# A change to a kernel

A Trainium2 kernel in raw Bass. Each change is traced through the code before it is run; then its result is given, and at the end why.

## The inputs

From the reference program:

~~~python
D_MODEL = 2048
BATCH = 1
SEQ = 256
DEPTH = 1
DEC_BATCH = 8
DEC_SEQ = 1
PAST_LEN = 2048
PAGE_SIZE = 128
POOL_WIDTH = D_MODEL // 2
POOL_WINDOWS = (2, 4, 8, 16)
N_POOL_GROUPS = len(POOL_WINDOWS)
POOL_GROUP = POOL_WIDTH // N_POOL_GROUPS
POOL_HIST = max(POOL_WINDOWS) - 1
CONV_WIDTH = D_MODEL // 2
CONV_K = 3
CONV_HIST = CONV_K - 1
D_FF = 4 * D_MODEL
IN_WIDTH = POOL_WIDTH + 3 * CONV_WIDTH + 2 * D_MODEL
N_ADA = 6
ALPHA = (2 * DEPTH) ** 0.25
BETA = (8 * DEPTH) ** -0.25
LN_EPS = 1e-5
kernel_name = "gated_pool_shortconv_deepnorm_adaln_step"
_drawn_inputs = setup_inputs
def setup_inputs(seed: int = 0) -> dict:
    key = jax.random.key(seed)
    ks = jax.random.split(key, 32)
    f32 = jnp.float32
    def nrm(k, shape, s):
        return jax.random.normal(k, shape, f32) * s
    d = {}
    d["x_prompt"] = nrm(ks[0], (BATCH, SEQ, D_MODEL), 1.0)
    d["x_sample"] = nrm(ks[1], (DEC_BATCH, DEC_SEQ, D_MODEL), 1.0)
    d["state_pool"] = nrm(ks[2], (DEPTH, DEC_BATCH, POOL_HIST, POOL_WIDTH), 1.0)
    d["state_conv"] = nrm(ks[3], (DEPTH, DEC_BATCH, CONV_HIST, CONV_WIDTH), 1.0)
    d["c_prompt"] = nrm(ks[4], (BATCH, D_MODEL), 1.0)
    d["c_sample"] = nrm(ks[5], (DEC_BATCH, D_MODEL), 1.0)
    d["w_ada"] = nrm(ks[6], (DEPTH, D_MODEL, N_ADA * D_MODEL), 0.3 * D_MODEL ** -0.5)
    d["b_ada"] = nrm(ks[7], (DEPTH, N_ADA * D_MODEL), 0.02)
    d["w_in"] = nrm(ks[8], (DEPTH, D_MODEL, IN_WIDTH), D_MODEL ** -0.5)
    d["pool_grp_w"] = nrm(ks[9], (DEPTH, N_POOL_GROUPS, POOL_GROUP, POOL_GROUP), POOL_GROUP ** -0.5)
    d["pool_scale"] = 1.0 + nrm(ks[10], (DEPTH, POOL_WIDTH), 0.1)
    d["conv_w"] = nrm(ks[11], (DEPTH, CONV_K, CONV_WIDTH), CONV_K ** -0.5)
    d["w_pool_up"] = nrm(ks[12], (DEPTH, POOL_WIDTH, D_MODEL), POOL_WIDTH ** -0.5)
    d["w_conv_up"] = nrm(ks[13], (DEPTH, CONV_WIDTH, D_MODEL), CONV_WIDTH ** -0.5)
    d["w_o"] = nrm(ks[14], (DEPTH, D_MODEL, D_MODEL), BETA * D_MODEL ** -0.5)
    d["ln1_g"] = 1.0 + nrm(ks[15], (DEPTH, D_MODEL), 0.05)
    d["ln1_b"] = nrm(ks[16], (DEPTH, D_MODEL), 0.02)
    d["w_ff1"] = nrm(ks[17], (DEPTH, D_MODEL, D_FF), D_MODEL ** -0.5)
    d["b_ff1"] = nrm(ks[18], (DEPTH, D_FF), 0.02)
    d["w_ff2"] = nrm(ks[19], (DEPTH, D_FF, D_MODEL), BETA * D_FF ** -0.5)
    d["b_ff2"] = nrm(ks[20], (DEPTH, D_MODEL), 0.02)
    d["ln2_g"] = 1.0 + nrm(ks[21], (DEPTH, D_MODEL), 0.05)
    d["ln2_b"] = nrm(ks[22], (DEPTH, D_MODEL), 0.02)
    return d
def setup_inputs(seed=0):
    import zlib
    import numpy as np
    out = dict(_drawn_inputs(seed))
    spreads = {}
    factors = {'pool_scale': 7.652, 'ln1_b': 2.88, 'b_ff1': 8.0, 'b_ff2': 8.0, 'ln2_b': 2.831}
    for name, (base, spread) in spreads.items():
        noise = np.random.default_rng([zlib.crc32(name.encode()), seed]).standard_normal(out[name].shape)
        drawn = base * np.exp(spread * noise) if base else spread * noise
        out[name] = __import__('jax').numpy.asarray(drawn.astype(out[name].dtype))
    for name, factor in factors.items():
        out[name] = (out[name] * factor).astype(out[name].dtype)
    return out
~~~

## The kernel

This version passes the check below. Parts that the changes do not touch are left out, as marked.

~~~python
from contextlib import ExitStack
import concourse.bass as bass
from concourse import mybir
F32 = mybir.dt.float32
F32R = mybir.dt.float32r
ALU = mybir.AluOpType
ACT = mybir.ActivationFunctionType
ds = bass.ds
P = 128
D = 2048
PROMPT = 256
NS = 8
TOK = PROMPT + NS
SEQS = 1 + NS
NT = D // P
PT = NT // 2
POOL_W = (2, 4, 8, 16)
HIST = max(POOL_W) - 1
CH = 2
# ... lines 20 to 23 left out
KC = 4
UC = 512
MT = UC // P
US = KC * UC
RAW = 4
HL = 2
BANKS = 4
AR = 2
ADA_UNITS = D // P // KC
GW = 512
PAIRS = 4
HU = 7
HW = 2 * UC
# ... lines 37 to 39 left out
U_WO = U_UP + 16
U_FF = U_WO + 16
T_GRP = 4 * U_GRP
T_UP = T_GRP + PT
# ... lines 44 to 56 stand in the diff
V_BADA, V_BFF2, V_G2 = 128, 224, 240
V_B2 = 256
V_ALL = 272
VECTORS = ((V_BFF1, 4 * NT, "b_ff1"), (V_PSCALE, PT, "pool_scale"), (V_CONV, TAPS * PT, "conv_w"),
# ... lines 61 to 66 stand in the diff
GAP_FIRST, GAP_NEXT = 2, (4, 3, 3)
U2_ALL = KC + 3
LN_D = 3 + MT
C_ID, C_SEL = 0, 128
C_FIX = C_SEL + GROUP * SEQS
# ... lines 72 to 77 left out
def build_layer(nc, a, o):
    with ExitStack() as ctx:
# ... lines 80 to 91 left out
        ada_raw = sb("ada_raw", [P, AR, US])
# ... lines 93 to 104 left out
        ada = sb("ada", [P, 6 * NT, SEQS])
        c_t = sb("c_t", [P, NT, C_AT + 32])
        ada_row = sb("ada_row", [P, UC])
        cst = sb("cst", [P, C_ALL])
        hist_sum = sb("hist_sum", [P, PT, NS])
        hist_conv = sb("hist_conv", [P, PT, NS * CH])
        small = sb("small", [P, MT, NS])
        ident = cst[:, C_ID:C_ID + P]
# ... lines 113 to 118 left out
        first_ada = [[eight_tiles(PB, 8 * u) for u in range(ADA_UNITS)],
# ... lines 120 to 124 left out
        seq_tmp = G[:, 2 * NT - 1, 0:NT * SEQS].rearrange("p (t s) -> p t s", t=NT)
        res_bias = G[:, NT + 10, 0:NT * SEQS].rearrange("p (t s) -> p t s", t=NT)
        res_scale = G[:, NT + 10, NT * SEQS:NT * SEQS + NT]
        alpha_b = G[:, NT + 10, NT * (SEQS + 1):NT * (SEQS + 1) + NT]
        pair, sum_x = Uf[:, 8:10, :], Uf[:, 10:12, :]
        early_sum, last_sum, off_sq, guess, var = (Uf[:, 16 + i, :] for i in range(5))
        banks = ctx.enter_context(nc.psum_tensor("main", [P, BANKS, 512], F32))
        bank = [banks[:, i, :] for i in range(BANKS)]
# ... lines 133 to 137 left out
        ada_landed = [sem(f"ada_landed{i}") for i in range(AR)]
        first_landed = [sem(f"first_landed{i}") for i in range(2 * ADA_UNITS)]
# ... lines 140 to 152 left out
        ada_ready = sem("ada_ready")
# ... lines 154 to 156 left out
        x_psum, x_ready = sem("x_psum"), sem("x_ready")
# ... lines 158 to 172 left out
        state_out, stage_out, y_out = sem("state_out"), sem("stage_out"), sem("y_out")
        def rows(w):
            return w.rearrange("(u c p) n -> u p c n", c=KC, p=P)
        w_ada, w_in, w_pu, w_cu, w_o, w_ff1, w_ff2 = (
            rows(a[n][0]) for n in ("w_ada", "w_in", "w_pool_up", "w_conv_up", "w_o", "w_ff1", "w_ff2"))
        w_grp = a["pool_grp_w"][0].rearrange("g (c p) n -> g p c n", p=P)
        ada_u = slots
        w_half = a["w_in"][0].rearrange("(h c p) n -> h p c n", c=2, p=P)
# ... lines 181 to 185 left out
        y_bank = bank + [ps_ada, ps_adat, ps_a, ps_b]
# ... lines 187 to 203 left out
        def gap_used(k):
            return AR + (A_WO - 2) * ADA_UNITS + k + 1
# ... lines 206 to 209 left out
        def half_cols(n):
            return slice(n % HU * HW, n % HU * HW + HW)
# ... lines 212 to 215 left out
        def _(sp):
            def load_main(s, n, src, size=US):
                sp.wait_ge(unit_split, slot_free(n))
                chunks = size // src.shape[-1]
                dst = raw[:, s, 0:size].rearrange("p (c n) -> p c n", c=chunks)
                sp.dma_start(dst, src).then_inc(raw_landed[s], 16)
            def load_ada(b, u, col):
                s = u % AR
                sp.wait_ge(ada_used, slot_free(ADA_UNITS * (b - 2) + u))
                sp.dma_start(ada_u[:, s], w_ada[u][:, :, ds(col, UC)]).then_inc(ada_landed[s], 16)
            def load_pair(b, j, col):
                for u in range(j + 1 - AR, j + 1):
                    load_ada(b, u, col)
            def load_first(b, u):
                for h, tile in enumerate((SH1, SC1)):
                    col = (tile + 2 * b) * P
                    sp.dma_start(first_ada[b][u][:, :, h * 2 * P:(h + 1) * 2 * P],
                                 w_ada[u][:, :, col:col + 2 * P]).then_inc(first_landed[ADA_UNITS * b + u], 16)
            def load_in(n):
                if n < 2 * HU:
                    load_main(n % RAW, n, w_half[n // HU][:, :, half_cols(n)])
                else:
                    load_main(n % RAW, n, w_in[0][:, :, n * UC:(n + 1) * UC])
            sp.dma_start(raw[0:SEQS - NS, 3, :], a["c_prompt"]).then_inc(c_landed, 16)
            sp.dma_start(raw[SEQS - NS:SEQS, 3, :], a["c_sample"]).then_inc(c_landed, 16)
            sp.dma_start(cst[:, :], a["cst"]).then_inc(c_landed, 16)
            xp = a["x_prompt"][0].rearrange("(t p) n -> t p n", p=P)
            sp.dma_start(x_sample, a["x_sample"][:, 0, :]).then_inc(x_landed, 16)
# ... lines 244 to 273 stand in the diff
                    n0 = sp.snap(q * 16 + i * 4)
                    for j in range(4):
# ... lines 276 to 298 stand in the diff
                elif k < 2:
                    sp.wait_ge(ada_used, gap_used(-1))
                elif k < GAP_HELD:
                    sp.wait_ge(part_done, done(U_WO - 1))
                else:
                    sp.wait_ge(part_done, done(U_FF - 1))
                col = (GA2 + 4 + k // ADA_UNITS * 4) * P
                sp.dma_start(gap_slot[k], w_ada[k % ADA_UNITS][:, :, col:col + UC]).then_inc(gap_landed[k], 16)
            def load_ff1(q, i, j):
                load_main(j, q * 32 + i * 4 + U_FF + j, w_ff1[j][:, :, ds((q * 4 + i) * UC, UC)])
            def load_ff2(q):
                with sp.Fori(0, 4) as i:
# ... lines 311 to 324 stand in the diff
            for k in range(GAP_HELD, GAP_ADA - 2):
                load_gap(k)
            load_ff1(0, 1, 0)
            for k in range(GAP_ADA - 2, GAP_ADA):
                load_gap(k)
            for j in range(1, 4):
                load_ff1(0, 1, j)
            with sp.Fori(2, 4) as i:
# ... lines 333 to 335 left out
            with sp.Fori(1, 4) as q:
                with sp.Fori(0, 4) as i:
# ... lines 338 to 341 left out
            for c, t in ((0, 0), (0, 1), (1, 0), (1, 1), (0, 2), (1, 2), (2, 0), (2, 1), (2, 2), (3, 0), (3, 1), (3, 2)):
                cols = slice(c * UC, (c + 1) * UC)
                wait_y_copied(sp, c, t)
                if t < 2:
                    sp.dma_start(yp[t][:, cols], raw[:, t, cols]).then_inc(y_out, 16)
                else:
                    sp.dma_start(o["y_sample"][:, 0, cols], raw[0:NS, t, cols]).then_inc(y_out, 16)
            sp.wait_ge(y_out, 12 * 16)
        @block.gpsimd
        def _(pool):
            nc.gpsimd.memset(c_t[:, :, :], 0.0).then_inc(zeroed, 1)
            pool.dma_start(hist[0:NS * HIST, 0:PT * P],
# ... lines 354 to 363 stand in the diff
            pool.wait_ge(hist_ready, 1)
            pool.wait_ge(z_ready, 1)
            def window(dst, src, first, step):
                g_tt(dst[:, first:PT, step:PROMPT], src[:, first:PT, step:PROMPT],
# ... lines 368 to 375 left out
            for g, s in enumerate(sums):
# ... lines 377 to 381 left out
            for g, s in enumerate(sums):
                g_ts(A8[:, 2 * g:2 * g + 2, :], s, 1.0 / POOL_W[g], None, ALU.mult)
            pool.drain()
            g_tt(A8, A8, z8, ALU.subtract)
            pool.drain()
            g_cp(U[:, POOL_HI:POOL_HI + PT, :], A8)
# ... lines 388 to 393 stand in the diff
                             (o["new_conv_prompt"][0][0], vs[V_AT:V_AT + CH]),
                             (o["new_conv_sample"][0][:, CH - 1, :], vs[V_AT + CH:V_AT + CH + NS])):
                pool.dma_start(dst, src[:, 0:PT * P]).then_inc(stage_out, 16)
            pool.wait_ge(state_out, 2 * 16)
            pool.wait_ge(stage_out, 4 * 16)
            pool.wait_ge(part_done, done(U_WO - 1))
            nc.gpsimd.memset(sum_x, 0.0).then_inc(sum_zeroed, 1)
# ... lines 401 to 407 stand in the diff
            g_tt(sh2, sh2, seq_tmp, ALU.add)
            g_tt(sc2, sc2, per_seq(V_G1), ALU.mult)
            pool.drain().then_inc(u2_coef, 1)
            pool.wait_ge(ada_ready, G_ALL)
# ... lines 412 to 415 left out
            g_tt(res_bias, res_bias, alpha_b.unsqueeze(2).to_broadcast([P, NT, SEQS]), ALU.add)
# ... lines 417 to 423 left out
            g_tt(xs, xs, res_bias[:, :, 1:SEQS], ALU.add)
# ... lines 425 to 433 left out
        def _(act):
# ... lines 435 to 438 left out
            def load_rows(at, rows_, name):
                c, r = divmod(at, P)
# ... lines 441 to 446 left out
            def copy_row(g, b):
                if isinstance(b, int) and b < 2:
                    act.wait_ge(first_rows, b + 1)
                else:
                    act.wait_ge(ada_used, (b - 1) * ADA_UNITS + AR)
                if isinstance(b, int) and b == 0:
                    act.wait_ge(vec_psum, 1)
                else:
                    act.wait_ge(adat_ready, g)
                nc.scalar.copy(ada_row[:, :], ps_ada[:, :]).then_inc(row_copied, 1)
            def copy_x(tiles):
                for t in tiles:
                    act.wait_ge(x_psum, t + 1)
                    src = bank[t] if t < KC else x_bank[t % 2]
# ... lines 461 to 464 left out
                    r.then_inc(x_ready, 1)
            def half_u(h):
                act.wait_ge(ada_ready, h + 1)
                for t in (2 * h, 2 * h + 1):
                    nc.scalar.activation(Uf[:, KC + t, 0:PROMPT], X[:, t, 0:PROMPT], ACT.Identity,
                                         bias=ada[:, SH1 + t, 0:1], scale=ada[:, SC1 + t, 0:1])
# ... lines 471 to 473 left out
            def half_of(w, h):
                return w[:, 0, :].rearrange("p (c n) -> p c n", c=2)[:, :, h * UC:(h + 1) * UC]
# ... lines 476 to 479 left out
            copy_row(0, 0)
# ... lines 481 to 483 left out
            for n in range(N_IN):
                hi_part((n + 1) % RAW, (n + 1) // RAW, n + 1)
                if n == 5:
                    copy_row(1, 1)
                if n == 6:
# ... lines 489 to 495 stand in the diff
                    for e in range(2):
                        b = act.snap(q * 4 + h * 2 + e)
                        n0 = act.snap(q * 16 + h * 8 + 4 * e)
                        for j in range(4):
                            if j == 3 and e == 1:
                                copy_row(q * 2 + h + 1, b)
# ... lines 502 to 504 left out
            for i in range(3):
                for j in range(4):
                    if j == 3 and i == 1:
                        copy_row(G_LAST, A_LAST + 1)
                    hi_part((j + 1) % RAW, i + 12 + (j + 1) // 4, i * 4 + 48 + (j + 1))
            def sigmoid(t, n, count):
                act.wait_ge(gates_ready, count)
                return nc.scalar.activation(G[:, t:t + n, :], G[:, t:t + n, :], ACT.Sigmoid)
            for j in range(4):
                if j == 3:
                    copy_row(G_LAST + 1, A_LAST + 3)
# ... lines 516 to 518 left out
            sigmoid(28, 4, 5).then_inc(sig_ready, 1)
            for j in range(1, 4):
                hi_part((j + 1) % RAW, 16 + (j + 1) // 4, U_GRP + j + 1, GW if j < 3 else US)
            act.wait_ge(state_psum, 1)
# ... lines 523 to 542 stand in the diff
                                     ACT.Square).then_inc(ln_sq, 1)
            def last_squares(l):
                act.wait_ge(u2_coef, 1)
                nc.scalar.activation(hist_sum[:, 0, 0:1], ones[:, 0:1], ACT.Sqrt)
# ... lines 547 to 565 left out
            def scale_u2(t):
                nc.scalar.activation(Uf[:, t + t // 4 * 4 + 4, 0:PROMPT], G[:, t, 0:PROMPT], ACT.Identity,
                                     bias=ada[:, SH2 + t, 0:1], scale=ada[:, SC2 + t, 0:1])
# ... lines 569 to 587 left out
            def ff_quarter(q, first=False, last=False):
                for i in range(4):
                    for j in range(4):
# ... lines 591 to 594 left out
                        if first and i == 0 and j == 1:
                            copy_row(G_WO, A_WO + 2)
# ... lines 597 to 606 left out
            with act.Fori(1, 3) as q:
# ... lines 608 to 617 left out
            for c, t in by_act:
# ... lines 619 to 621 left out
                nc.scalar.copy(raw[0:n, t, c * UC:(c + 1) * UC], y_bank[k % len(y_bank)][0:n, :]).then_inc(y_by_act, 1)
        @block.vector
        def _(dve):
# ... lines 625 to 630 left out
            def take_ada(g, *tiles):
                dve.wait_ge(adat_ready, g + 1)
                w = len(tiles) * SEQS
                src = ps_adat[:, 0:MT * w].rearrange("p (t s) -> p t s", t=MT)
                for k, tile in enumerate(tiles):
                    at = w - SEQS * (k + 1)
                    bias = vec[:, ds(tile + V_BADA, MT)].unsqueeze(2).to_broadcast([P, MT, SEQS])
                    r = tt(ada[:, ds(tile, MT), :], src[:, :, at:at + SEQS], bias, ALU.add)
                r.then_inc(ada_ready, 1)
# ... lines 640 to 644 left out
            def make_u(q):
                dve.drain()
                for k in range(KC):
                    t = q * KC + k
                    ts(Uf[:, ds(q * 8 + KC + k, 1), 0:PROMPT], X[:, ds(t, 1), 0:PROMPT],
                       ada[:, ds(t + SC1, 1), 0:1].rearrange("p a b -> p (a b)"),
                       ada[:, ds(t + SH1, 1), 0:1].rearrange("p a b -> p (a b)"), ALU.mult, ALU.add)
                t = q * KC
                lo4 = ds(q * 8 + KC, KC)
                s = Uf[:, lo4, PROMPT:TOK]
                tt(s, X[:, ds(t, KC), PROMPT:TOK], ada[:, ds(t + SC1, KC), 1:SEQS], ALU.mult)
                dve.drain()
                tt(s, s, ada[:, ds(t + SH1, KC), 1:SEQS], ALU.add)
            def split_u(q):
                hi4, lo4 = ds(q * 8, KC), ds(q * 8 + KC, KC)
# ... lines 660 to 664 left out
            cp(c_t[:, :, C_AT:C_AT + SEQS], ps_adat[:, 0:NT * SEQS].rearrange("p (t s) -> p t s", t=NT)).then_inc(c_t_ready, 1)
# ... lines 666 to 668 left out
            for t in (SC1, SC2):
# ... lines 670 to 674 left out
            hc = ps_b[:, PT * NS:PT * NS * 3].rearrange("p (t s k) -> p t s k", t=PT, k=CH)
            hd = hist_conv[:, :, :].rearrange("p t (k s) -> p t k s", k=CH)
            for k in range(CH):
# ... lines 678 to 681 left out
            def lo_piece(n, p):
# ... lines 683 to 686 left out
                if n < 2 * HU:
# ... lines 688 to 690 left out
                else:
                    cols = slice(p * UC, (p + 1) * UC)
                    lo, r, hi = w_lo[:, n % HL, cols], raw[:, n % RAW, cols], w_hi[:, n % HL, cols]
                r = tt(lo, r, hi.bitcast(F32), ALU.subtract)
                if n < 2 * HU:
# ... lines 696 to 698 left out
            def take_half(h):
                dve.wait_ge(adat_ready, h + 1)
                src = ps_adat[:, 0:MT * SEQS].rearrange("p (t s) -> p t s", t=MT)
                for k, tile in enumerate((SH1 + 2 * h, SC1 + 2 * h)):
                    bias = vec[:, V_BADA + tile:V_BADA + tile + 2].unsqueeze(2).to_broadcast([P, 2, SEQS])
                    r = tt(ada[:, tile:tile + 2, :], src[:, 2 * k:2 * k + 2, :], bias, ALU.add)
                r.then_inc(ada_ready, 1)
# ... lines 706 to 708 left out
                tt(s2, X[:, x2, PROMPT:TOK], ada[:, SC1 + 2 * h:SC1 + 2 * h + 2, 1:SEQS], ALU.mult)
                dve.drain()
                tt(s2, s2, ada[:, SH1 + 2 * h:SH1 + 2 * h + 2, 1:SEQS], ALU.add).then_inc(u_samples, 1)
# ... lines 712 to 715 left out
            dve.wait_ge(x_ready, KC)
# ... lines 717 to 721 left out
            def half_block(n):
                for p in range(PAIRS):
                    t = n % HU * 8 + 2 * p
# ... lines 725 to 727 left out
                    if n < HU:
# ... lines 729 to 735 left out
                    if n == HU - 1 and p == 0:
                        take_half(1)
                    if n == HU - 1 and p == 2:
# ... lines 739 to 772 left out
            def in_block(q, i, steady=True, first=0):
                for j in range(first, 4):
                    last = q == 3 and i == 3 and j == 3 if isinstance(q, int) else False
                    lo_part((j + 1) % RAW, q * 16 + 4 * i + j + 1, GW if last else US)
                    for m in range(MT):
# ... lines 778 to 780 left out
                        if first:
                            cp(dst, bank[m][:, 0:TOK]).then_inc(psum_free, 1)
                        else:
                            tt(dst, bank[m][:, 0:TOK], dst, ALU.add).then_inc(psum_free, 1)
# ... lines 785 to 787 left out
                        split_u(q + 1)
                    if not steady and not first:
                        if 4 * i + j >= 11:
                            dve.drain().then_inc(gates_ready, 1)
# ... lines 792 to 800 stand in the diff
                    in_block(q, i)
                    if i % 2:
                        take_ada(q * 2 + 1 + i // 2, q * 4 + 16 * i - 12, q * 4 + 16 * i + 4)
            for i in range(4):
                in_block(3, i, steady=False)
# ... lines 806 to 812 stand in the diff
                    t = 2 * g + m
                    ts(Uf[:, POOL_LO + t, :], bank[t % BANKS][:, 0:TOK], vec[:, V_PSCALE + t:V_PSCALE + t + 1],
                       None, ALU.mult).then_inc(psum_free, 1)
                if g < 3:
# ... lines 817 to 823 left out
            def up_block(n):
                for j in range(4):
                    lo_part((j + 1) % RAW, n * 4 + U_UP + j + 1)
                    if j % 2 == 0:
                        continue
                    for m in range(MT):
                        dve.wait_ge(part_done, done(n * 4 + U_UP + j, m))
                        g = G[:, ds(n * 4 + NT * (j // 2) + m, 1), :].rearrange("p a n -> p (a n)")
                        tt(g, bank[m][:, 0:TOK], g, ALU.mult).then_inc(psum_free, 1)
                dve.drain()
# ... lines 834 to 846 stand in the diff
                    dve.wait_ge(part_done, done(n, m))
                    xt = X[:, ds(x0 + m, 1), 0:PROMPT].rearrange("p a n -> p (a n)")
                    gt = ada[:, ds(x0 + gate + m, 1), :].rearrange("p a n -> p (a n)")
                    stt(xt, bank[m][:, 0:PROMPT], gt[:, 0:1], xt, ALU.mult, ALU.add)
                    tt(small[:, m, :], bank[m][:, PROMPT:TOK], gt[:, 1:SEQS], ALU.mult).then_inc(psum_free, 1)
                dve.drain()
                xs = X[:, ds(x0, MT), PROMPT:TOK]
                tt(xs, xs, small[:, :, :], ALU.add)
            dve.wait_ge(x_scaled, 1)
            def pairs(x0):
                dve.drain()
                tt(pair, X[:, ds(x0, 2), :], X[:, ds(x0 + 2, 2), :], ALU.add)
# ... lines 859 to 889 left out
            def last_gated(n, gate):
                dve.drain()
                for m in range(MT):
# ... lines 893 to 895 left out
                    tt(small[:, m, :], bank[m][:, PROMPT:TOK], gt[:, 1:SEQS], ALU.mult)
                    stt(G[:, t, 0:PROMPT], bank[m][:, 0:PROMPT], gt[:, 0:1], G[:, t, 0:PROMPT],
# ... lines 898 to 922 left out
                tt(G[:, t:t + n, cols], G[:, t:t + n, cols], off[:, cols].unsqueeze(1).to_broadcast([P, n, w]),
                   ALU.subtract)
            def normalise(t, n, cols):
                w = cols.stop - cols.start
# ... lines 927 to 937 stand in the diff
                early_norm(0, j)
            last_gated(15 + U_WO, GA1)
            prompt, sample, every = slice(0, PROMPT), slice(PROMPT, TOK), slice(0, TOK)
            def sample_u2():
# ... lines 942 to 945 left out
                sc, sh = (ada[:, v:v + NT, 1:SEQS].rearrange("p (c e) n -> p c e n", e=KC) for v in (SC2, SH2))
# ... lines 947 to 980 left out
            def ff_quarter(q, first=False, last=False):
                for i in range(4):
                    for j in range(4):
                        if j == 2:
                            for m in range(MT):
                                t = 4 * i + m
                                dve.wait_ge(part_done, done(q * 32 + U_FF + 4 * i + 3, m))
                                bias = vec[:, ds(q * 16 + V_BFF1 + t, 1)]
                                r = ts(PB[:, H_LO + t, :], bank[m][:, 0:TOK], bias, 0.0, ALU.add, ALU.max)
# ... lines 990 to 996 left out
                        if first and i == 0 and j == 3:
                            take_ada(G_WO, GA2 + 4, GA2 + 8, GA2 + 12)
                dve.wait_ge(res_ready, 1)
                for i in range(4):
                    for j in range(4):
                        if j == 2:
                            if last and i == 3:
                                last_gated(q * 32 + U_FF + 31, GA2)
                            else:
                                add_gated(q * 32 + U_FF + 19 + 4 * i, 4 * i, GA2)
# ... lines 1007 to 1018 left out
            with dve.Fori(1, 3) as q:
# ... lines 1020 to 1028 left out
            for c, t in by_dve:
                k = 3 * c + t
                dve.wait_ge(y_psum, k + 1)
                cp(raw[:, t, c * UC:(c + 1) * UC], y_bank[k % len(y_bank)][:, :]).then_inc(y_by_dve, 1)
        @block.tensor
        def _(pe):
# ... lines 1035 to 1040 left out
            def w_of(s, c, m, width=UC):
                cols = slice(c * width + m * P, c * width + (m + 1) * P)
                return w_hi[:, s, cols], w_lo[:, s, cols]
            def tile_of(tensor, t):
                return tensor[:, ds(t, 1), :].rearrange("p a n -> p (a n)")
            def unit(j, n, t0, hi, lo, first=True, last=True, early=None):
                pe.wait_ge(unit_split, split_done(n))
                for m in range(MT):
# ... lines 1049 to 1052 left out
                    for c in range(KC):
                        r = three(bank[m][:, 0:TOK], w_of(j % HL, c, m), tile_of(hi[0], hi[1] + c),
                                  tile_of(lo[0], lo[1] + c), first and c == 0, last and c == KC - 1)
                    r.then_inc(part_done, 1)
            def four_chunks(u, w, at=C_AT, first=True, last=True):
                for j in range(KC):
                    r = mm(ps_ada[32 * j:32 * j + 32, :], c_t[:, KC * u + j, ds(at, 32)], w[:, j, :],
                           start=first and u == 0, stop=last and u == ADA_UNITS - 1)
                return r
            def hist_sums():
                pe.wait_ge(hist_landed, 2 * 16)
                for t in range(PT):
                    g = C_HIST + NS * (t // 2)
                    mm(ps_b[:, NS * t:NS * (t + 1)], hist[0:NS * HIST, t * P:(t + 1) * P],
                       cst[0:NS * HIST, g:g + NS], start=True, stop=True)
            def hist_turn():
                for t in range(PT):
                    c0 = PT * NS + NS * CH * t
                    r = nc.tensor.transpose(ps_b[:, c0:c0 + NS * CH], hist[0:NS * CH, (PT + t) * P:(PT + t + 1) * P],
                                            ident[0:NS * CH, 0:NS * CH])
                r.then_inc(hist_psum, 1)
            def first_unit(b, u):
                if b and u == 0:
                    pe.wait_ge(row_copied, b)
                pe.wait_ge(first_landed[ADA_UNITS * b + u], 2 * 16)
                r = four_chunks(u, first_ada[b][u])
                if u == ADA_UNITS - 1:
                    r.then_inc(first_rows, 1)
                elif b and u < AR:
                    r.then_inc(ada_used, 1)
            def half_unit(n):
                h = n // HU
                pe.wait_ge(u_ready, h + 1)
                for p in range(PAIRS):
# ... lines 1087 to 1089 left out
                    for e in range(2):
                        for c in range(2):
                            r = three(bank[p % 2 * 2 + e][:, 0:TOK], w_of(n % HL, c, 2 * p + e, HW), U[:, 2 * h + c, :],
                                      U[:, KC + 2 * h + c, :], c == 0, c == 1)
                    r.then_inc(part_done, 1)
            def ada_unit(b, u, g, at, first, last):
                pe.wait_ge(ada_landed[u % AR], ((b - 2) * 2 + u // AR + 1) * 16)
                if u == 0 and first:
                    pe.wait_ge(row_copied, g)
                four_chunks(u, ada_u[:, u % AR], at, first, last).then_inc(ada_used, 1)
            def ada_pair(b, j, g, at, first, last):
                if j % AR == 0:
                    for u in range(j, j + AR):
                        ada_unit(b, u, g, at, first, last)
            def ada_turn(g, blocks=1):
                pe.wait_ge(row_copied, g + 1)
                if not (isinstance(g, int) and g == 0):
                    pe.wait_ge(ada_ready, g)
                w = blocks * SEQS
                for m in range(MT):
                    r = mm(ps_adat[:, w * m:w * (m + 1)], ada_row[:, m * P:(m + 1) * P],
                           cst[:, C_SEL:C_SEL + w], start=True, stop=True)
                r.then_inc(adat_ready, 1)
            pe.sem_inc(part_done, HL * MT)
            pe.wait_ge(c_landed, 3 * 16)
            for t in range(NT):
                r = nc.tensor.transpose(ps_adat[:, SEQS * t:SEQS * (t + 1)], raw[0:SEQS, 3, t * P:(t + 1) * P],
                                        ident[0:SEQS, 0:SEQS])
# ... lines 1118 to 1120 left out
            for t in range(NT):
                c0 = PROMPT + NS * t
                nc.tensor.transpose(bank[0][:, c0:c0 + NS], x_sample[:, t * P:(t + 1) * P], ident[0:NS, 0:NS])
            def turn_x(tiles):
                for t in tiles:
                    if t >= KC + 2:
                        pe.wait_ge(x_ready, t - 1)
                    b = bank[t] if t < KC else x_bank[t % 2]
# ... lines 1129 to 1134 stand in the diff
            nc.tensor.transpose(ps_a[:, 0:P], ada_row[:, 0:P], ident)
            nc.tensor.transpose(ps_a[:, P:2 * P], ada_row[:, P:2 * P], ident)
            nc.tensor.transpose(ps_a[:, 2 * P:V_ALL], ada_row[0:V_ALL - 2 * P, 2 * P:3 * P],
                                ident[0:NT, 0:NT]).then_inc(vec_psum, 1)
# ... lines 1139 to 1147 stand in the diff
                    first_unit(1, 1)
                if n == 5:
                    first_unit(1, 2)
# ... lines 1151 to 1159 stand in the diff
                    pe.wait_ge(vec_ready, 1)
# ... lines 1161 to 1167 stand in the diff
            def in_unit(q, i, j):
                unit(j, q * 16 + i * 4 + j, q * 64 + i * 16 + 4 * j, (U, q * 8), (U, q * 8 + KC))
            with pe.Fori(1, 3) as q:
                with pe.Fori(0, 2) as h:
                    for e in range(2):
                        for j in range(4):
                            ada_pair(q * 4 + h * 2 + e, j, q * 2 + h + 1, SEQS * (e + 1), e == 0, e == 1)
                            pe.wait_ge(u_ready, q + 2)
                            in_unit(q, h * 2 + e, j)
                    ada_turn(q * 2 + h + 1, 2)
            pe.wait_ge(u_ready, 5)
            with pe.Fori(0, 2) as h:
                for e in range(2):
                    for j in range(4):
                        ada_pair(h * 2 + e + A_LAST, j, h + G_LAST, SEQS * (e + 1), e == 0, e == 1)
                        in_unit(3, h * 2 + e, j)
# ... lines 1184 to 1190 stand in the diff
                    pe.wait_ge(psum_free, bank_free(T_GRP + t))
                    for c in range(2):
                        k = 2 * g + c
                        r = three(bank[t % BANKS][:, 0:TOK], w_of(g % HL, c, m, 2 * P), U[:, POOL_HI + k, :],
                                  U[:, POOL_LO + k, :], c == 0, c == 1)
                    r.then_inc(part_done, MT // 2)
            pe.wait_ge(proj_ready, 1)
            for t in range(PT):
                b, cols = (ps_a, ps_b)[t // 4], slice(t % 4 * P, t % 4 * P + P)
# ... lines 1200 to 1211 stand in the diff
                        pe.wait_ge(yp_ready, j + 1)
# ... lines 1213 to 1223 stand in the diff
            def pe_early_moment(l):
                pe.wait_ge(ln_sums, 3 * l + 1)
# ... lines 1226 to 1237 stand in the diff
                mm(ps_adat[:, 0:TOK], ones, last_sum, start=True, stop=False)
                pe.wait_ge(ln_d, LN_D * (l + 1))
                mm(ps_adat[:, 0:TOK], ones, G[:, NT - 1, :], start=False, stop=True).then_inc(ln_mean, 1)
                pe.wait_ge(ln_sums, 3 * l + 2)
# ... lines 1242 to 1244 left out
            def gap_ada(first, count):
                for k in range(first, first + count):
# ... lines 1247 to 1249 left out
                    b, u = divmod(k, ADA_UNITS)
                    four_chunks(u, gap_slot[k], b * SEQS, b == 0, b == 2).then_inc(ada_used, 1)
                return first + count
            at = gap_ada(0, GAP_FIRST)
            norm(0)
            def first_chunks(n, t0):
                pe.wait_ge(unit_split, split_done(n))
                for c in range(KC):
                    pe.wait_ge(u2_ready, c + 1)
                    for m in range(MT):
                        if c == 0:
                            pe.wait_ge(psum_free, bank_free(t0 + m))
                        r = three(bank[m][:, 0:TOK], w_of(0, c, m), U[:, c, :], U[:, KC + c, :], c == 0, False)
# ... lines 1263 to 1278 left out
            ada_turn(G_WO, 3)
            with pe.Fori(1, 4) as i:
                ff1_block(0, i)
            with pe.Fori(0, 4) as i:
                ff2_block(0, i)
            with pe.Fori(1, 3) as q:
                with pe.Fori(0, 4) as i:
                    ff1_block(q, i)
                with pe.Fori(0, 4) as i:
                    ff2_block(q, i)
            with pe.Fori(0, 4) as i:
                ff1_block(3, i)
            with pe.Fori(0, 3) as i:
# ... lines 1292 to 1294 left out
            for c in range(4):
# ... lines 1296 to 1299 left out
                for t in range(3):
                    k = 3 * c + t
                    if k >= len(y_bank):
                        wait_y_copied(pe, *divmod(k - len(y_bank), 3))
                    n, at = (P, t * P) if t < 2 else (NS, PROMPT)
                    for m in range(MT):
                        r = nc.tensor.transpose(y_bank[k % len(y_bank)][0:n, m * P:(m + 1) * P],
                                                X[:, MT * c + m, at:at + n], ident)
                    r.then_inc(y_psum, 1)
_INS = ["x_prompt", "x_sample", "state_pool", "state_conv", "c_prompt", "c_sample", "w_ada", "b_ada", "w_in",
        "pool_grp_w", "pool_scale", "conv_w", "w_pool_up", "w_conv_up", "w_o", "ln1_g", "ln1_b", "w_ff1", "b_ff1",
        "w_ff2", "b_ff2", "ln2_g", "ln2_b"]
_OUTS = {"y_prompt": (1, PROMPT, D), "y_sample": (NS, 1, D), "new_pool_prompt": (1, 1, HIST, D // 2),
         "new_conv_prompt": (1, 1, CH, D // 2), "new_pool_sample": (1, NS, HIST, D // 2),
         "new_conv_sample": (1, NS, CH, D // 2)}
def constants(np):
    c = np.zeros((P, C_ALL), np.float32)
    c[:, C_ID:C_ID + P] = np.eye(P, dtype=np.float32)
    for g in range(4):
        c[32 * g:32 * g + GROUP * SEQS, C_SEL:C_SEL + GROUP * SEQS] = np.eye(GROUP * SEQS, dtype=np.float32)
    for g, w in enumerate(POOL_W):
        for t in range(16):
            c[:, C_FIX + 16 * g + t] = w / min(w, t + 1)
        for s in range(NS):
            for h in range(HIST - (w - 1), HIST):
                c[s * HIST + h, C_HIST + NS * g + s] = 1.0
# ... lines 1326 to 1338 left out
~~~

## The check

Each version is built for the chip and then run in the instruction-level simulator with its race detector on. The run must end, and the outputs must be finite and agree with the reference within bounds. A version can fail by a data race, a semaphore race, a deadlock, NaN or inf, wrong values, a read of memory that it has not written, or a refusal by the build. The simulator fills memory that was never written with NaN and refuses most reads of bytes that still belong to an earlier tile.

## Change 1, to the kernel above

~~~diff
--- before.py
+++ after.py
@@ -44,13 +44,13 @@
 T_WO = T_UP + 2 * NT
 T_FF = T_WO + NT
 A_LAST = 12
-A_MORE = 16
-A_UP = 18
+A_UP = 16
+A_MIX = 19
 A_WO = 21
 GROUP = 3
 G_LAST = 7
-G_MORE = 9
-G_UP = 10
+G_UP = 9
+G_MIX = 10
 G_WO = 11
 G_ALL = 12
 V_BFF1, V_PSCALE, V_CONV, V_G1, V_B1 = 0, 64, 72, 96, 112
@@ -61,6 +61,8 @@
            (V_G1, NT, "ln1_g"), (V_B1, NT, "ln1_b"), (V_BADA, 6 * NT, "b_ada"),
            (V_BFF2, NT, "b_ff2"), (V_G2, NT, "ln2_g"), (V_B2, NT, "ln2_b"))
 SH1, SC1, GA1, SH2, SC2, GA2 = (NT * i for i in range(6))
+LATE_TILES = (GA1 + 12, SC2 + 4, SC2 + 8, GA2)
+MIX_TILES = (SH2 + 12, SC2 + 12)
 C_AT = (GROUP - 1) * SEQS
 GAP_ADA = 12
 GAP_HELD = 4
@@ -244,30 +246,32 @@
             for t in range(2):
                 sp.dma_start(x_rows[:, t, 0:UC], xp[t][:, 0:UC]).then_inc(x_landed, 16)
             first = raw[:, 0, :].rearrange("p (c n) -> p c n", c=2)
-            for u in range(ADA_UNITS - 1):
+            for u in range(ADA_UNITS):
                 load_first(0, u)
             sp.dma_start(first[:, :, 0:UC], w_half[0][:, :, 0:UC]).then_inc(half_landed, 16)
-            load_first(0, ADA_UNITS - 1)
             sp.dma_start(first[:, :, UC:HW], w_half[0][:, :, UC:HW]).then_inc(raw_landed[0], 16)
             load_in(1)
             load_in(2)
             sp.wait_ge(c_t_psum, 1)
-            for u in range(ADA_UNITS):
+            for u in range(ADA_UNITS - 1):
                 load_first(1, u)
                 load_in(3 + u)
+            load_first(1, ADA_UNITS - 1)
             load_pair(2, 1, (SH1 + 4) * P)
+            load_in(6)
             load_in(7)
             for t in range(2):
                 sp.dma_start(x_rows[:, t, UC:D], xp[t][:, UC:D]).then_inc(rest_landed, 16)
-            for n in (8, 9, 10):
-                load_in(n)
+            load_in(8)
+            load_in(9)
             load_pair(2, 3, (SH1 + 4) * P)
+            load_in(10)
             load_in(11)
+            load_pair(3, 1, (SC1 + 4) * P)
             load_in(12)
-            load_pair(3, 1, (SC1 + 4) * P)
             load_in(13)
+            load_pair(3, 3, (SC1 + 4) * P)
             load_in(14)
-            load_pair(3, 3, (SC1 + 4) * P)
             load_in(15)
             with sp.Fori(1, 3) as q:
                 with sp.Fori(0, 4) as i:
@@ -276,23 +280,23 @@
                         load_main(j, n0 + j, w_in[ds(q, 1)][0][:, :, ds((i * 4 + j) * UC, UC)])
                         if j % AR:
                             load_pair(q * 4 + i, j, (i * 16 + q * 4 + 4) * P)
-            with sp.Fori(0, 4) as i:
+            for i, tile in enumerate(LATE_TILES):
                 for j in range(4):
-                    load_main(j, i * 4 + 48 + j, w_in[3][:, :, ds((i * 4 + j) * UC, UC)])
+                    load_main(j, i * 4 + 48 + j, w_in[3][:, :, (i * 4 + j) * UC:(i * 4 + j + 1) * UC])
                     if j % AR:
-                        load_pair(i + A_LAST, j, (i * 4 + SC2 + 4) * P)
+                        load_pair(i + A_LAST, j, tile * P)
             for g in range(4):
                 load_main(g, U_GRP + g, w_grp[g], GW)
-                if g % AR:
-                    load_pair(A_MORE, g, (SH2 + 4) * P)
-            def load_up(n, col):
+            def load_up(n, with_ada):
                 for j in range(4):
                     load_main(j, n * 4 + U_UP + j, (w_pu if j < 2 else w_cu)[j % 2][:, :, ds(n * UC, UC)])
-                    if j % AR:
-                        load_pair(n + A_MORE + 1, j, col)
+                    if with_ada and j % AR:
+                        load_pair(n + A_UP, j, (n * NT + GA1) * P)
             def load_wo(n):
                 for j in range(4):
                     load_main(j, n * 4 + U_WO + j, w_o[j][:, :, ds(n * UC, UC)])
+                    if n < len(MIX_TILES) and j % AR:
+                        load_pair(n + A_MIX, j, MIX_TILES[n] * P)
             def load_gap(k):
                 if k in gap_after:
                     sp.wait_ge(ada_used, gap_used(gap_after[k]))
@@ -311,14 +315,16 @@
                     for j in range(4):
                         load_main(j, q * 32 + i * 4 + U_FF + 16 + j,
                                   w_ff2[ds(q * 4 + j, 1)][0][:, :, ds(i * UC, UC)])
-            load_up(0, (GA1 + 4) * P)
-            with sp.Fori(1, 4) as n:
-                load_up(n, (n * NT + SC1) * P)
+            with sp.Fori(0, 3) as n:
+                load_up(n, True)
+            load_up(3, False)
             load_wo(0)
             load_wo(1)
-            for k in range(GAP_HELD):
+            for k in range(2, GAP_HELD):
                 load_gap(k)
             load_wo(2)
+            for k in range(2):
+                load_gap(k)
             load_wo(3)
             for j in range(4):
                 load_ff1(0, 0, j)
@@ -354,10 +360,6 @@
                            a["state_pool"][0].rearrange("s h n -> (s h) n")).then_inc(hist_landed, 16)
             pool.dma_start(hist[0:NS * CH, PT * P:2 * PT * P],
                            a["state_conv"][0].rearrange("s h n -> (s h) n")).then_inc(hist_landed, 16)
-            pool.dma_start(o["new_pool_sample"][0][:, 0:HIST - 1, :],
-                           a["state_pool"][0][:, 1:HIST, :]).then_inc(state_out, 16)
-            pool.dma_start(o["new_conv_sample"][0][:, 0:CH - 1, :],
-                           a["state_conv"][0][:, 1:CH, :]).then_inc(state_out, 16)
             g_tt, g_ts, g_cp = nc.gpsimd.tensor_tensor, nc.gpsimd.tensor_scalar, nc.gpsimd.tensor_copy
             z8 = PB[:, Z:Z + PT, :]
             A8, B8 = Uf[:, POOL_LO:POOL_LO + PT, :], Uf[:, WIN:WIN + PT, :]
@@ -388,6 +390,10 @@
             pool.drain()
             g_tt(U[:, POOL_LO:POOL_LO + PT, :], A8, U[:, POOL_HI:POOL_HI + PT, :].bitcast(F32),
                  ALU.subtract).then_inc(pooled_ready, 1)
+            pool.dma_start(o["new_pool_sample"][0][:, 0:HIST - 1, :],
+                           a["state_pool"][0][:, 1:HIST, :]).then_inc(state_out, 16)
+            pool.dma_start(o["new_conv_sample"][0][:, 0:CH - 1, :],
+                           a["state_conv"][0][:, 1:CH, :]).then_inc(state_out, 16)
             pool.wait_ge(state_staged, 4)
             for dst, src in ((o["new_pool_prompt"][0][0], zs[0:HIST]),
                              (o["new_pool_sample"][0][:, HIST - 1, :], zs[HIST:HIST + NS]),
@@ -401,7 +407,7 @@
             def per_seq(col):
                 return vec[:, col:col + NT].unsqueeze(2).to_broadcast([P, NT, SEQS])
             sc2, sh2, ga2 = ada[:, SC2:SC2 + NT, :], ada[:, SH2:SH2 + NT, :], ada[:, GA2:GA2 + NT, :]
-            pool.wait_ge(ada_ready, G_UP + 1)
+            pool.wait_ge(ada_ready, G_MIX + 1)
             pool.wait_ge(mixed_ready, 4)
             g_tt(seq_tmp, sc2, per_seq(V_B1), ALU.mult)
             pool.drain()
@@ -489,7 +495,7 @@
                     half_u(1)
                 if 8 <= n < 14:
                     copy_x((2 * n - 12, 2 * n - 11))
-                if n == 13:
+                if n == 12:
                     copy_row(2, 3)
             with act.Fori(1, 3) as q:
                 with act.Fori(0, 2) as h:
@@ -523,20 +529,23 @@
             for rows_, stage in ((slice(0, HIST + NS), zs), (slice(V_AT, V_AT + CH + NS), vs)):
                 nc.scalar.copy(stage[rows_, 0:512], ps_a[rows_, :]).then_inc(state_staged, 1)
                 nc.scalar.copy(stage[rows_, 512:1024], ps_b[rows_, :]).then_inc(state_staged, 1)
-            def hi_up(n, turn=None):
+            def hi_up(n, turn=False):
                 for j in range(4):
                     if j == 3 and turn:
-                        copy_row(*turn)
+                        copy_row(G_UP, A_UP + 2)
                     hi_part((j + 1) % RAW, n + 17 + (j + 1) // 4, n * 4 + U_UP + j + 1)
-            def hi_wo(n):
+            def hi_wo(n, turn=False):
                 for j in range(4):
+                    if j == 3 and turn:
+                        copy_row(G_MIX, A_MIX + 1)
                     hi_part((j + 1) % RAW, n + 21 + (j + 1) // 4, n * 4 + U_WO + j + 1)
-            hi_up(0, turn=(G_MORE, A_MORE + 1))
-            with act.Fori(1, 3) as n:
+            with act.Fori(0, 2) as n:
                 hi_up(n)
-            hi_up(3, turn=(G_UP, A_UP + 2))
-            with act.Fori(0, 3) as n:
-                hi_wo(n)
+            hi_up(2, turn=True)
+            hi_up(3)
+            hi_wo(0)
+            hi_wo(1, turn=True)
+            hi_wo(2)
             def squares(l, c):
                 act.wait_ge(ln_d, LN_D * l + c + 1)
                 nc.scalar.activation(G[:, NT + 4 * c:NT + 4 * c + 4, :], G[:, 4 * c:4 * c + 4, :],
@@ -792,9 +801,10 @@
                         conv_step(4 * i + j)
             for n in range(2 * HU):
                 half_block(n)
+                if n == 2 * HU - 1:
+                    take_ada(2, SH1 + 4, SC1 + 4)
             lo_piece(2 * HU, PAIRS - 1)
             dve.wait_ge(x_ready, NT)
-            take_ada(2, SH1 + 4, SC1 + 4)
             in_block(0, 3, steady=False, first=2)
             with dve.Fori(1, 3) as q:
                 for i in range(4):
@@ -806,7 +816,7 @@
                 if i == 3:
                     lo_part(1, U_GRP + 1, GW)
                 if i % 2:
-                    take_ada(G_LAST + i // 2, SC2 + 4 * i, SC2 + 4 + 4 * i)
+                    take_ada(G_LAST + i // 2, *LATE_TILES[i - 1:i + 1])
             for g in range(4):
                 dve.wait_ge(part_done, done(U_GRP + g))
                 for m in range(2):
@@ -834,13 +844,11 @@
                 lo = Mf[:, ds(n * 4, MT), :]
                 tt(lo, G[:, ds(n * 4, MT), :], G[:, ds(n * 4 + NT, MT), :], ALU.add)
                 split(H[:, ds(n * 4 + MIX_HI, MT), :], M[:, ds(n * 4, MT), :], lo).then_inc(mixed_ready, 1)
-            up_block(0)
-            take_ada(G_MORE, SH2 + 4, GA1 + 4)
-            with dve.Fori(1, 3) as n:
+            with dve.Fori(0, 3) as n:
                 up_block(n)
+            take_ada(G_UP, GA1, SH2, SC2)
             dve.wait_ge(stage_out, 4 * 16)
             up_block(3)
-            take_ada(G_UP, GA1, SH2, SC2)
             def add_gated(n, x0, gate):
                 dve.drain()
                 for m in range(MT):
@@ -927,11 +935,13 @@
                 dve.drain()
                 return tt(G[:, t:t + n, cols], G[:, t:t + n, cols],
                           rstd[:, cols].unsqueeze(1).to_broadcast([P, n, w]), ALU.mult)
-            with dve.Fori(0, 3) as n:
+            for n in range(3):
                 for j in range(4):
                     lo_part((j + 1) % RAW, n * 4 + U_WO + j + 1)
                 add_gated(n * 4 + U_WO + 3, n * 4, GA1)
                 sum_in(0, n * 4)
+                if n == 1:
+                    take_ada(G_MIX, *MIX_TILES)
             early_total()
             for j in range(4):
                 lo_part((j + 1) % RAW, 12 + U_WO + j + 1)
@@ -1129,6 +1139,9 @@
                     for k in range(2):
                         r = nc.tensor.transpose(b[:, k * P:(k + 1) * P], x_rows[:, k, t * P:(t + 1) * P], ident)
                     r.then_inc(x_psum, 1)
+            def warm(count):
+                for k in range(count):
+                    nc.tensor.transpose(bank[3][:, 0:P], ident, ident)
             turn_x(range(KC))
             first_unit(0, 0)
             pe.wait_ge(vec_landed, len(VECTORS) * 16)
@@ -1139,9 +1152,13 @@
             first_unit(0, 1)
             hist_sums()
             hist_turn()
+            warm(4)
             first_unit(0, 2)
+            warm(5)
             first_unit(0, 3)
+            warm(5)
             ada_turn(0)
+            warm(24)
             for n in range(2 * HU):
                 if n == 3:
                     first_unit(1, 0)
@@ -1151,9 +1168,11 @@
                     first_unit(1, 3)
                 if n == HU - 1:
                     ada_turn(1)
-                if n >= HU and n % 2:
-                    b, j = divmod(n - HU, 4)
+                if n >= HU - 1 and n % 2 == 0:
+                    b, j = divmod(n - HU + 1, 4)
                     ada_pair(b + 2, j, 2, SEQS * (b + 1), b == 0, b == 1)
+                if n == 2 * HU - 1:
+                    ada_turn(2, 2)
                 half_unit(n)
                 if n == HU:
                     pe.wait_ge(rest_landed, 2 * 16)
@@ -1161,7 +1180,6 @@
                     pe.wait_ge(hist_ready, 1)
                 if HU <= n < HU + 6:
                     turn_x((2 * n - 10, 2 * n - 9))
-            ada_turn(2, 2)
             pe.wait_ge(psum_free, pair_free(PAIRS * 2 * HU + 1))
             for n in range(2 * HU, N_IN):
                 unit(n, n, 4 * n, (U, 0), (U, KC))
@@ -1184,7 +1202,6 @@
                 ada_turn(h + G_LAST, 2)
             pe.wait_ge(pooled_ready, 1)
             for g in range(4):
-                ada_pair(A_MORE, g, G_MORE, SEQS, True, False)
                 pe.wait_ge(unit_split, split_done(U_GRP + g))
                 for m in range(2):
                     t = 2 * g + m
@@ -1200,12 +1217,10 @@
                 nc.tensor.transpose(b[0:HIST + NS, cols], PB[:, Z + t, PROMPT - HIST:TOK], ident)
                 r = mm(b[V_AT:V_AT + CH + NS, cols], PB[:, CC + t, PROMPT - CH:TOK], ident, start=True, stop=True)
             r.then_inc(state_psum, 1)
-            def up_block(n):
+            def up_block(n, with_ada=True):
                 for j in range(4):
-                    if n == 0:
-                        ada_pair(A_MORE + 1, j, G_MORE, 2 * SEQS, False, True)
-                    else:
-                        ada_pair(n - 1 + A_UP, j, G_UP, (n - 1) * SEQS, n == 1, n == 3)
+                    if with_ada:
+                        ada_pair(n + A_UP, j, G_UP, n * SEQS, n == 0, n == 2)
                     k = KC * (j % 2)
                     hi, lo = (((U, POOL_HI + k), (U, POOL_LO + k)), ((U, CONV_HI + k), (H, XC + k)))[j // 2]
                     if j < 2:
@@ -1213,11 +1228,10 @@
                     else:
                         pe.wait_ge(yc_ready, 1)
                     unit(j, n * 4 + U_UP + j, n * 8 + T_UP + 4 * (j // 2), hi, lo, j % 2 == 0, j % 2 == 1)
-            up_block(0)
-            ada_turn(G_MORE, 2)
-            for n in range(1, 4):
+            for n in range(3):
                 up_block(n)
             ada_turn(G_UP, 3)
+            up_block(3, with_ada=False)
             def pe_early_mean(l):
                 pe.wait_ge(ln_in, 2 * l + 1)
                 mm(ps_a[:, 0:TOK], ones, early_sum, start=True, stop=True).then_inc(ln_mean, 1)
@@ -1226,12 +1240,16 @@
                 mm(ps_b[:, 0:TOK], ones, G[:, NT, :], start=True, stop=False)
             def wo_block(n, early={}):
                 for j in range(4):
+                    if n < len(MIX_TILES):
+                        ada_pair(n + A_MIX, j, G_MIX, SEQS * (n + 1), n == 0, n == 1)
                     pe.wait_ge(mixed_ready, j + 1)
                     unit(j, n * 4 + U_WO + j, n * 4 + T_WO, (H, MIX_HI + KC * j), (M, KC * j),
                          j == 0, j == 3, early.get(j))
             pe.wait_ge(avg_ready, 1)
             for n in range(3):
                 wo_block(n)
+                if n == 1:
+                    ada_turn(G_MIX, 2)
             wo_block(3, early={0: lambda: pe_early_mean(0), 3: lambda: pe_early_moment(0)})
             def norm(l):
                 pe.wait_ge(ln_in, 2 * l + 2)
~~~

### Trace

1. Hunks in order.
 - Constants: blocks 16 to 18 become the UP group (turn 9) and 19, 20 the MIX group (turn 10). `LATE_TILES` and `MIX_TILES` are new.
 - SP prologue: `load_first`, `load_in` and `load_pair` are reordered (`raw`, ada slots).
 - SP late part: w_in[3] loop unrolled, ada pairs taken out of the grouped weights, `load_up(n, with_ada)`, MIX pairs in `load_wo`, gap loads 2, 3 before 0, 1.
 - Pool: two DRAM-to-DRAM state copies move later; the wait becomes `G_MIX + 1`.
 - ACT: `copy_row(2, 3)` moves to n == 12; row copies move in `hi_up` and `hi_wo`.
 - DVE: `take_ada` calls move; tile arguments change; the w_o loop is unrolled.
 - PE: `warm` writes `bank[3][:, 0:P]`; ada pairs move to even n; turn 2 moves into n == 13; UP and MIX groups move.

2. Does block numbering still meet `ada_used`? Two counts come from `first_unit(1, 0)` and `(1, 1)`, then four per block from block 2.
 - `copy_row(2, 3)` waits 2*4+2 = 10, which is blocks 2 and 3.
 - `copy_row(G_UP, 18)` waits 17*4+2 = 70, which is blocks 2 to 18.
 - `copy_row(G_MIX, 20)` waits 78, and `gap_used(-1)` = 2 + 19*4 = 78.
 
 All agree.

3. Could the new prologue close a cycle? PE takes (b,j) at n = 6: (2,0), n = 8: (2,2), n = 10: (3,0), n = 12: (3,2). At n = 6 the first unit wants `row_copied` 2, given by `copy_row(1, 1)` at ACT n == 5. SP puts pair (2,1) after `load_in(5)`; its slots come free from the `first_unit(1, ...)` calls at n = 3. Pair (2,3) follows `load_in(9)` and needs PE n = 6. Pair (3,1) follows 11 and needs n = 8. Pair (3,3) follows 13 and needs n = 10. No printed edge points forward past the loads already issued.

4. ACT at n == 12 has already made the hi part of unit 13. Its `copy_x((12, 13))` needs `turn_x` at PE n = 11, and the row copy needs the pair at PE n = 12, ahead of `half_unit(12)`. `ada_turn(2, 2)` at n = 13 needs `row_copied` 3 and `ada_ready` 2; the latter comes from `take_half(1)` at DVE n = 6. DVE takes turn 2 after `half_block(13)`. This closes.

5. Are the row offsets right? `C_AT` = 18. MIX uses at = 9, then 18, so block 19 lies in rows 9 to 17 and block 20 in rows 0 to 8. `take_ada` with two tiles reads offset 9, then 0. UP uses at = 0, 9, 18, giving rows 18, 9, 0, and `take_ada` reads 18, 9, 0. Both match.

6. UP and MIX turns. In block n == 2 PE issues the last UP pair at j = 2; ACT copies the row at j == 3, after the hi part of unit 3. `ada_turn(G_UP, 3)` follows, and DVE takes it after its third `up_block`. In w_o block 1 the same shape holds: `ada_turn(G_MIX, 2)` wants `ada_ready` 10, given by turn 9. Gap loads 2 and 3 take the `part_done` branch unless `gap_after`, whose lines are left out, names them. Loads 0 and 1 wait 78, reached in `wo_block(1)`, whose weights went out earlier. This closes on the printed lines.

7. Pool state copies: they still precede `pool.wait_ge(state_out, 2 * 16)` and touch only inputs and outputs. This closes.

8. Is every tile of `ada` still made? Bases are SH1 0, SC1 16, GA1 32, SH2 48, SC2 64, GA2 80. The first turns give 0 to 3 and 16 to 19. Turn 2 gives 4 and 20. The loop `take_ada(q * 2 + 1 + i // 2, q * 4 + 16 * i - 12, q * 4 + 16 * i + 4)` gives 8, 24, 40, 56 for q = 1 and 12, 28, 44, 60 for q = 2. LATE gives 44, 68, 72, 80. UP gives 32, 48, 64. MIX gives 60, 76. The gap gives 84, 88, 92.
 
 Starts 36 (GA1+4) and 52 (SH2+4) are missing, while 44 and 60 come twice. The old `take_ada(G_MORE, SH2 + 4, GA1 + 4)` supplied them.

9. Who reads tile 36? `add_gated(n * 4 + U_WO + 3, n * 4, GA1)` with n = 1 has x0 = 4, so `gt = ada[:, ds(x0 + gate + m, 1), :]` reads 36 to 39. No printed line writes those columns, so this is a read of memory that has not been written. Pool later reads 52 to 55 through `sh2`. This is a sure fault, but it lies well into the run.

10. Who else uses `bank[3]` when `warm` writes it? `turn_x(range(KC))` puts x tile 3 into `bank[3]` and raises `x_psum` to 4. ACT reads it in `copy_x`: `act.wait_ge(x_psum, t + 1)`, `src = bank[t] if t < KC`, then `x_ready`. PE must therefore be ordered after the completion of that copy, directly or through another engine, before the next write.

11. PE lines between that transpose and `warm(4)`:
 - `first_unit(0, 0)` and `first_unit(0, 1)` wait only on `first_landed`, raised by SP DMAs that wait for no x copy.
 - `vec_landed` is raised by vector loads. Their issuing lines are left out; the loader is defined ahead of `copy_x`.
 - `hist_landed` comes from Pool's opening DMAs.
 
 None of the visible waits stands for `x_ready`. `warm(5)` after `first_unit(0, 2)` and again after `(0, 3)` adds only `first_landed`. The first possible order is `row_copied` 1 inside `ada_turn(0)`, after fourteen warm transposes.

12. Was the old code ordered here? Its next write of `bank[3]` was in `half_unit(0)`, behind `pe.wait_ge(u_ready, h + 1)`; DVE has `dve.wait_ge(x_ready, KC)` ahead of the half blocks. `warm` goes ahead of that chain. The Trainium skill's page on PSUM says that TensorE writing while ScalarE reads one bank and quadrant is a collision which the hardware does not arbitrate. `bank[3][:, 0:P]` also overlaps the very columns of x tile 3. The call of `copy_x` for tiles 0 to 3 is left out, but no place for it on ACT gives PE a wait before `warm(4)`, short of the vector loads being issued after it has completed.

13. Weighing. Two faults stand: an unordered PE write into `bank[3]` against ScalarE's read near the start, and unwritten gate and shift tiles read in the w_o stage. The second is certain from the printed lines and would show as a read of unwritten memory if the run got that far. The first comes much earlier and is what a race detector reports. The forecast is a data race on `bank[3]`, with a read of unwritten memory as the next most likely outcome.

Verdict before the run: it fails with a data race (chance of passing: 3 in 100).

### Result

The version failed with a data race.

~~~text
PsumBankConflict: PSUM bank conflict (core 0): PE WRITE(main) and the earlier Activation READ(main) both use PSUM bank 3, partitions 0-31, and nothing orders them: the earlier instruction is Activation instruction #14 and engine PE is only synchronized with Activation instructions through #0.
Prior Instruction I-820 : ACT TensorCopy wait:S[x_psum]>=4 out=[dt.float32@X_set+792:[[4224, 128], [1, 256]]] in=[dt.float32@main_set+1536:[[2048, 128], [1, 256]]]  update:S[x_ready]++1
Current Instruction I-4305 :  PE Matmult out=[dt.float32@main_set+1536:[[2048, 128], [1, 128]]] in=[dt.float32@cst_set:[[251, 128], [1, 128]], dt.float32@cst_set:[[251, 128], [1, 128]]] start_tensor_calc=True stop_tensor_calc=True is_transpose=True tile_size=(128, 128) tile_position=(0, 0) 
~~~

## Trying a fix

Steps 10 to 12 found this: PE instruction I-4305 is a `warm` transpose, I-820 the `x_psum` 4 copy of x tile 3. Warming needs banks already ordered free: `ps_adat` before turn 0, `ps_ada` after. Step 8's tiles 36 and 52 are mended too.

~~~diff
--- before.py
+++ after.py
@@ -62,6 +62,6 @@
            (V_BFF2, NT, "b_ff2"), (V_G2, NT, "ln2_g"), (V_B2, NT, "ln2_b"))
 SH1, SC1, GA1, SH2, SC2, GA2 = (NT * i for i in range(6))
-LATE_TILES = (GA1 + 12, SC2 + 4, SC2 + 8, GA2)
-MIX_TILES = (SH2 + 12, SC2 + 12)
+LATE_TILES = (GA1 + 4, SC2 + 4, SC2 + 8, GA2)
+MIX_TILES = (SH2 + 4, SC2 + 12)
 C_AT = (GROUP - 1) * SEQS
 GAP_ADA = 12
@@ -1140,7 +1140,7 @@
                         r = nc.tensor.transpose(b[:, k * P:(k + 1) * P], x_rows[:, k, t * P:(t + 1) * P], ident)
                     r.then_inc(x_psum, 1)
-            def warm(count):
+            def warm(count, out=ps_adat):
                 for k in range(count):
-                    nc.tensor.transpose(bank[3][:, 0:P], ident, ident)
+                    nc.tensor.transpose(out[:, 0:P], ident, ident)
             turn_x(range(KC))
             first_unit(0, 0)
@@ -1159,5 +1159,5 @@
             warm(5)
             ada_turn(0)
-            warm(24)
+            warm(24, ps_ada)
             for n in range(2 * HU):
                 if n == 3:
~~~

`first_unit(0, 0)` needs `c_t`, so its wait should already order DVE's read of `ps_adat`. Before `warm(24)`, `row_copied` 1 orders ACT's read of `ps_ada`, and `first_unit(1, 0)` restarts that bank. Turn 0 overwrites the columns of `ps_adat` that DVE reads. The corrected tuples cover all 24 starts of `ada` once. The risk is a further reader or a reordered load in left-out lines, such as `gap_after`; a pass is likely. Chance of passing: 82 in 100.

The patched version passed the check.

The pass confirms that moving the filler off `bank[3]` ends the race, and the check accepts the new tuples; neither hunk was run alone, nor the patched version on a chip. It cures both faults with no wait added: all 38 warm transposes stay, and no overlap is given up. That `first_unit(0, 0)` orders the read of `ps_adat` was inferred from left-out lines. No other printed place needs mending.

## Why change 1 failed

The rule is in the Trainium skill's page on PSUM: TensorE and ScalarE may not use one bank and quadrant unordered. Before the change, `u_ready` stood between the copy and the next write of the bank; the lines that raise `u_ready` are left out, so that it covers the copy is inferred from step 12 and from the pass of the kernel above.

A chip is exposed too. If the accesses overlap, that page gives `PSUM_COLLISION` and wrong reads, and an early write would also replace x data not yet copied. How often they would meet is not run.

The trace in hindsight. The forecast of a data race was right. Steps 10 to 12 decided it, and they hold.

Steps 11 and 12 left open whether the vector loads, whose issuing lines are left out, order the copy; "only synchronized with Activation instructions through #0" settles that they do not. Where `copy_x` is called stays open. Step 6 left `gap_after` open, and the pass of the patched version shows no fault there.

The second fault, in steps 8 and 9, was not reached by the failing run. The patched version does not have it: `GA1 + 4` is 36 and `SH2 + 4` is 52. That the read of unwritten memory would be reported is not run, since the race and the tuples were mended together.

To carry over. When filler matmuls or transposes are added to a PSUM bank, find the earlier reads and writes of that bank and its quadrants on other engines and check that PE is ordered after their completion, directly or through another engine, before the first filler. A wait on a DMA landing covers such an access only where the DMA was itself issued after that access had completed. When tile lists are regrouped, list all the starts and look for missing and doubled ones.
